# A change to a kernel

A Trainium2 kernel in raw Bass. Each change is traced through the code before it is run; then its result is given, and at the end why.

## The inputs

From the reference program:

~~~python
D_MODEL = 1024
BATCH = 1
SEQ = 256
DEPTH = 2
N_MIXERS = 2
N_GLA_LAYERS = (DEPTH + 1) // 2
N_DIFF_LAYERS = DEPTH // 2
RMS_EPS = 1e-6
GLA_HEADS = 4
GLA_DK = D_MODEL // 2 // GLA_HEADS
GLA_DV = D_MODEL // GLA_HEADS
GLA_GATE_RANK = 16
GLA_TAU = 16.0
GLA_CHUNK = 64
GLA_QK = GLA_HEADS * GLA_DK
GLA_V = GLA_HEADS * GLA_DV
GLA_IN = 2 * GLA_QK + 2 * GLA_V + GLA_GATE_RANK
DIFF_HEADS = D_MODEL // 128
DIFF_DH = 64
DIFF_DV = 2 * DIFF_DH
DIFF_QK = 2 * DIFF_HEADS * DIFF_DH
DIFF_VW = DIFF_HEADS * DIFF_DV
DIFF_IN = 2 * DIFF_QK + DIFF_VW
ROPE_DIMS = DIFF_DH // 4
ROPE_THETA = 500000.0
Q_BLOCK = 128
PEER_HEADS = 8
PEER_NKEYS = 128
PEER_N_EXPERTS = PEER_NKEYS * PEER_NKEYS
PEER_DKEY = 128
PEER_TOPK = 16
PEER_TOKEN_BLOCK = 128
kernel_name = "hybrid_gla_diffattn_peer"
_drawn_inputs = setup_inputs
def setup_inputs(seed: int = 0) -> dict:
    key = jax.random.key(seed)
    ks = jax.random.split(key, 24)
    f32 = jnp.float32
    D = D_MODEL
    def nrm(k, shape, scale):
        return jax.random.normal(k, shape, f32) * scale
    x = jax.random.normal(ks[0], (BATCH, SEQ, D), f32)
    positions = jnp.broadcast_to(jnp.arange(SEQ, dtype=jnp.int32)[None, :], (BATCH, SEQ))
    return {
        "x": x,
        "positions": positions,
        "norm_mix": 1.0 + nrm(ks[1], (DEPTH, D), 0.02),
        "norm_ffn": 1.0 + nrm(ks[2], (DEPTH, D), 0.02),
        "norm_final": 1.0 + nrm(ks[3], (D,), 0.02),
        "gla_w_in": nrm(ks[4], (N_GLA_LAYERS, D, GLA_IN), D ** -0.5),
        "gla_w_gate_up": nrm(ks[5], (N_GLA_LAYERS, GLA_GATE_RANK, GLA_QK), GLA_GATE_RANK ** -0.5),
        "gla_b_gate": nrm(ks[6], (N_GLA_LAYERS, GLA_QK), 0.1),
        "gla_norm": 1.0 + nrm(ks[7], (N_GLA_LAYERS, GLA_HEADS, GLA_DV), 0.02),
        "gla_w_out": nrm(ks[8], (N_GLA_LAYERS, GLA_V, D), GLA_V ** -0.5),
        "diff_w_in": nrm(ks[9], (N_DIFF_LAYERS, D, DIFF_IN), D ** -0.5),
        "diff_lambda_q1": nrm(ks[10], (N_DIFF_LAYERS, DIFF_DH), 0.1),
        "diff_lambda_k1": nrm(ks[11], (N_DIFF_LAYERS, DIFF_DH), 0.1),
        "diff_lambda_q2": nrm(ks[12], (N_DIFF_LAYERS, DIFF_DH), 0.1),
        "diff_lambda_k2": nrm(ks[13], (N_DIFF_LAYERS, DIFF_DH), 0.1),
        "diff_norm": 1.0 + nrm(ks[14], (N_DIFF_LAYERS, DIFF_HEADS, DIFF_DV), 0.02),
        "diff_w_out": nrm(ks[15], (N_DIFF_LAYERS, DIFF_VW, D), DIFF_VW ** -0.5),
        "peer_w_query": nrm(ks[16], (DEPTH, D, PEER_HEADS * 2 * PEER_DKEY), D ** -0.5),
        "peer_sub_keys": nrm(ks[17], (DEPTH, PEER_HEADS, 2, PEER_NKEYS, PEER_DKEY), PEER_DKEY ** -0.5),
        "peer_u": nrm(ks[18], (DEPTH, PEER_N_EXPERTS, D), D ** -0.5),
        "peer_v": nrm(ks[19], (DEPTH, PEER_N_EXPERTS, D), PEER_HEADS ** -0.5),
    }
def setup_inputs(seed=0):
    import zlib
    import numpy as np
    out = dict(_drawn_inputs(seed))
    spreads = {}
    factors = {'norm_final': 3.006, 'diff_lambda_q1': 6.422, 'diff_norm': 3.406}
    for name, (base, spread) in spreads.items():
        noise = np.random.default_rng([zlib.crc32(name.encode()), seed]).standard_normal(out[name].shape)
        drawn = base * np.exp(spread * noise) if base else spread * noise
        out[name] = __import__('jax').numpy.asarray(drawn.astype(out[name].dtype))
    for name, factor in factors.items():
        out[name] = (out[name] * factor).astype(out[name].dtype)
    return out
~~~

## The kernel

This version passes the check below. Parts that the changes do not touch are left out, as marked.

~~~python
import math
from contextlib import ExitStack
import numpy as np
import concourse.bass as bass
from concourse import mybir
P = 128
D = 1024
KD = D // P
SEQ = 256
NT = SEQ // P
EPS = 1e-6
NEG = -3.0e38
# ... lines 13 to 15 left out
DH, DDH, DDV = 8, 64, 128
ROPE, THETA = 16, 500000.0
PH, NK, TOPK = 8, 128, 16
HP = 2 * PH
SLOTS = PH * TOPK
PICKS = NT * SLOTS
NEXP = NK * NK
DIAGS = 8
LIST = 2 * TOPK
LISTS = SLOTS // LIST
TILES = 2 * NT
ROWS = TILES * SLOTS
FILL_NS = 1000
START = (0, 128, 256, 384)
BASE = (134, 262)
FINAL = 434
LANDED = 4
APART = 2
AHEAD = 7
TICKS = ROWS + LANDED + 4
IN_T, IN_STEP, TURN = 5, 0.65, 1.5
# ... lines 37 to 42 stand in the diff
FFN_T = OUT_END[1] + 1
# ... lines 44 to 55 stand in the diff
UNITS = (("q", 0), ("q", 1), ("k", 0), ("k", 1), ("v", 0), ("v", 1), ("r", 0), ("r", 1), ("v", 2), ("out", 0),
         ("out", 1), ("query", 0), ("v", 3), ("scores", 0), ("r", 2), ("r", 3), ("out", 2), ("out", 3), ("query", 1), ("scores", 1), ("query", 2),
# ... lines 58 to 64 stand in the diff
SUM_T = [n + LANDED + SUM_LAG for n in range(ROWS)]
WBLK = KD * 512
A_Q, A_K, A_V, A_R, A_HX, A_KEYT = 24576, 25600, 26624, 28672, 28672, 30720
A_WQ = 8192
A_AT, A_ST, A_KN = (2560, 0), (3072, 512, 1536), 4096
A_QRY, A_SC = 2560, (3072, 3584, 0, 512)
A_HN, A_CAND, A_EQ = 26624, 28672, 29184
A_FIRST = (28928, 29440)
L_GG, L_TS, L_TI, L_TIF, L_BS, L_BP, L_PAF, L_IJ, L_SM, L_END = 0, 256, 320, 384, 448, 480, 512, 576, 640, 644
# ... lines 74 to 86 left out
ROW = 2 * D
# ... lines 88 to 90 left out
def homes():
    home, turn, before, last, used = [], [], [], {}, {}
    for n in range(ROWS):
        if n < len(FIRST):
            at = FIRST[n]
        elif n < SLOTS:
            at = EARLY[(n - len(FIRST)) % len(EARLY)]
        else:
            at = LATE[(n - SLOTS) % len(LATE)]
# ... lines 100 to 106 left out
SUMMED = [n for n in range(ROWS) if n not in ADDED]
# ... lines 108 to 111 left out
def trunk_kernel(nc, x, x_t, gains_t, positions, norm_ffn, norm_final,
# ... lines 113 to 116 left out
    i32, u32 = mybir.dt.int32, mybir.dt.uint32
    ALU, ACT, AX = mybir.AluOpType, mybir.ActivationFunctionType, mybir.AxisListType
    ctx = ExitStack()
    with ctx:
# ... lines 121 to 123 left out
        def S(name):
            if name not in sems:
                sems[name] = ctx.enter_context(nc.semaphore(name))
            return sems[name]
        arena = sb("arena", [P, 32768])
        h = sb("h", [P, NT, D])
        hnT = sb("hnT", [P, NT, KD, P])
        raw = sb("raw", [P, 4, D])
# ... lines 132 to 135 left out
        hrows = sb("hrows", [P, NT, D])
        gains = sb("gains", [P, 52])
        stat = sb("stat", [P, 66])
        gate_up = hrows[0:GRANK, 1, 0:GH * GDK]
        gate_low = hrows[0:GRANK, 1, GH * GDK:GH * GDK + SEQ]
        pos_i = sb("pos_i", [P, NT], i32)
        w_glr = sb("w_glr", [P, KD, GRANK])
        g_e3 = sb("g_e3", [P, D])
        work = sb("work", [P, 8 * D])
# ... lines 145 to 157 left out
        ST_SS, ST_V, ST_Y, ST_T, ST_DEC, ST_Y0 = 0, 8, 16, 24, 32, 64
# ... lines 159 to 163 left out
        def x1(unit, off=0, n=D):
            return work[:, unit * D + off:unit * D + off + n]
# ... lines 166 to 180 left out
        def u_row(n):
            return pair(n)[:, 0:D]
        def v_row(n):
            return pair(n)[:, D:ROW]
# ... lines 185 to 192 left out
        def _(sp):
# ... lines 194 to 203 left out
            sp.dma_start(hrows[:, 1, :], norm_ffn[0].rearrange("(a n) -> a n", a=1).broadcast_to([P, D])
# ... lines 205 to 214 left out
            sp.dma_start(ar(A_GAIN, D), norm_ffn[1].rearrange("(a n) -> a n", a=1).broadcast_to([P, D])
                         ).then_inc(S("gffn1_loaded"), 16)
            def load_halves(m, first, w, blocks):
                for j in range(2 * blocks):
                    n = HALVES * m + first + j
                    if n == 0:
                        sp.wait_ge(S("listed"), NT * LISTS)
                    if n % HALVES in KEPT:
                        if m:
                            continue
                        if KEPT[n] in EARLY:
                            sp.wait_ge(S("v_used"), summed_to(max(p for p in range(SLOTS) if HOME[p] == KEPT[n])))
# ... lines 227 to 236 left out
            sp.dma_start(ar(A_GAIN, D), norm_final.rearrange("(a n) -> a n", a=1).broadcast_to([P, D])
                         ).then_inc(S("gfinal_loaded"), 16)
            sp.wait_ge(S("out_ready"), 1)
            sp.dma_start(out[0, 0:P, :], ar(A_FINAL, D)).then_inc(S("out_stored"), 16)
            sp.wait_ge(S("out_ready"), 2)
            sp.dma_start(out[0, P:2 * P, 0:512], ar(A_FINAL + D, 512)).then_inc(S("out_stored"), 16)
# ... lines 243 to 245 left out
        def _(pool):
# ... lines 247 to 272 left out
            for n in range(ROWS - APART):
# ... lines 274 to 287 left out
                if n == SLOTS:
# ... lines 289 to 294 left out
                pool.indirect_dma_start(
                    pair(n), None, table,
                    bass.IndirectOffsetOnAxis(ap=places[:, o:o + 1].bitcast(u32), axis=0)
                    ).then_inc(S(f"pair_loaded_{HOME[n]}"), 16)
            half_rows = peer_uv.rearrange("l e (w d) -> (l e w) d", w=2)
            for n in range(ROWS - APART, ROWS):
                pool.wait_ge(S("v_used"), summed_to(BEFORE[n]))
                o = n - (ROWS - APART)
                pool.indirect_dma_start(
                    u_row(n), None, half_rows,
                    bass.IndirectOffsetOnAxis(ap=apart_u[:, o:o + 1].bitcast(u32), axis=0)
                    ).then_inc(S(f"u_loaded{n}"), 16)
            for n in range(ROWS - APART, ROWS):
                o = n - (ROWS - APART)
                pool.indirect_dma_start(
                    v_row(n), None, half_rows,
                    bass.IndirectOffsetOnAxis(ap=apart_v[:, o:o + 1].bitcast(u32), axis=0)
                    ).then_inc(S(f"pair_loaded_{HOME[n]}"), 16)
        @block.tensor
        def _(pe):
# ... lines 315 to 388 left out
            def gla_kv(n):
# ... lines 390 to 397 left out
                for hh in range(GH):
                    o = (2, 0, 0)[n] * BANK + hh * GDV
                    last = nc.tensor.matmul(
                        bank_all[:, o:o + GDV],
                        arena[r0:r0 + GCH, A_KN + (m * GH + hh) * P:A_KN + (m * GH + hh + 1) * P],
                        arena[r0:r0 + GCH, A_V + m * D + hh * GDV:A_V + m * D + (hh + 1) * GDV],
                        start=True, stop=True)
                last.then_inc(S("kv_done"), 1)
            def gla_out(m):
# ... lines 407 to 411 left out
                for hh in range(GH):
                    o = 2 * BANK + hh * GDV
                    nc.tensor.matmul(bank_all[:, o:o + GDV], ar(A_AT[m] + hh * P, P), ar(A_V + m * D + hh * GDV, GDV),
# ... lines 415 to 423 left out
            def o_transposes(m):
# ... lines 425 to 427 left out
                for k in range(KD):
# ... lines 429 to 431 left out
                    last = nc.tensor.transpose(bank_all[:, c:c + P], ar(A_R + m * D + k * P, P), ident[:])
# ... lines 433 to 450 left out
            def query(m, b, beside=None):
# ... lines 452 to 455 left out
                for g in range(4):
                    for k in range(KD):
                        if n in QUERY_T:
                            at(QUERY_T[n] + query_ticks(n) * (KD * g + k + 1) / (4 * KD))
                        last = nc.tensor.matmul(dst[:, g * P:(g + 1) * P], query_block(b)[:, k * 512 + g * P:k * 512 + (g + 1) * P],
                                                ar(A_HN + m * D + k * P, P), start=(k == 0), stop=(k == KD - 1))
# ... lines 462 to 473 left out
            def expert_sum(n):
                tile = n // SLOTS
                if n % SLOTS == 0 and tile >= NT:
# ... lines 477 to 482 left out
                for half in range(2):
                    last = nc.tensor.matmul(bank(2 * (tile % NT) + half),
                                            diags[:, slot * P:(slot + 1) * P],
                                            v_row(n)[:, half * 512:(half + 1) * 512],
                                            start=(n == SUMMED[0] or n % SLOTS == 0), stop=(n % SLOTS == SLOTS - 1))
                    if n == ROWS - 1 and half == 0:
# ... lines 489 to 491 left out
            def at(t):
                nonlocal summed
                while summed < ROWS and SUM_T[summed] < int(t):
                    if summed not in ADDED:
                        expert_sum(summed)
                    summed += 1
# ... lines 498 to 516 left out
            def diff(m, t):
                def scores(n):
                    hh = n % DH
                    if n % DH:
# ... lines 521 to 529 left out
                def attn_transposes(n):
                    pe.wait_ge(S("attn_ready"), n + 1)
                    if n >= 2:
                        pe.wait_ge(S("attnT_ready"), n - 1)
                    for kt in range(m + 1):
                        last = nc.tensor.transpose(bank(2 * m + n % 2)[:, kt * P:(kt + 1) * P],
                                                   x1(X_ATT, n % 2 * 256 + kt * P, P), ident[:])
                    last.then_inc(S("attn_transposed"), 1)
                def outputs(n):
                    hh = n % DH
                    pe.wait_ge(S("attnT_ready"), n + 1)
                    for kt in range(m + 1):
                        last = nc.tensor.matmul(bank_all[:, 4 * BANK + hh * P:4 * BANK + (hh + 1) * P],
                                                x1(X_ATT, 512 + n % 2 * 256 + kt * P, P),
                                                ar(A_DV + kt * D + hh * DDV, DDV),
# ... lines 545 to 559 stand in the diff
                pe.wait_ge(S("mix_rows"), m + 1)
                if m == 0:
                    pe.wait_ge(S("scores_out"), 4 * NT)
                turn(x1(X_HX), 4, "mix_turned")
                at(t + IN_T)
                pe.wait_ge(S("mix_T"), m + 1)
                for b in range(6):
                    if b == 4:
                        at(t + IN_END[3])
                        pe.wait_ge(S("rope_ready"), 2 * m + 1)
                        turn(x1(X_Q), 6, "q_turned")
                    if b > 3:
                        pe.wait_ge(S("in1_evicted"), 6 * m + b - 1)
                    block1(t + IN_END[b] - KD * IN_STEP, bank((6, 7, 4, 5, 4, 5)[b]))
                at(t + IN_END[5])
                pe.wait_ge(S("rope_ready"), 2 * m + 2)
                pe.wait_ge(S("q_T"), m + 1)
                turn(x1(X_K), 6, "k_turned")
                at(t + ATT_T)
# ... lines 579 to 584 stand in the diff
                at(t + OUT_T + 1)
                pe.wait_ge(S("o1_T"), m + 1)
                for b in range(2):
                    block1(t + OUT_END[b] - KD * IN_STEP, bank(4 + b))
                at(t + FFN_T + 3)
                pe.wait_ge(S("ffn1_rows"), m + 1)
                turn(hrows[:, m, :], 6, "ffn1_turned")
                at(t + Q_T)
# ... lines 593 to 670 left out
            at(QUERY_T[2])
# ... lines 672 to 679 left out
            at(QUERY_T[7] + QUERY_TICKS + 2)
# ... lines 681 to 685 left out
        def _(act):
# ... lines 687 to 692 left out
            def root(n, width):
                act.wait_ge(S("mean_ready"), n)
                A(stat[:, ST_T:ST_T + width], stat[:, ST_V:ST_V + width], ACT.Sqrt).then_inc(S("root_ready"), 1)
            def hx_rows():
                act.preload_act_table(ACT.Sqrt)
                act.wait_ge(S("x0_loaded"), 16)
                A(raw[:, 0, :], h[:, 0, :], ACT.Square, accum_out=stat[:, ST_SS:ST_SS + 1]
                  ).then_inc(S("squares_summed"), 1)
                root(1, NT)
# ... lines 702 to 727 left out
            def first_scores_out(half):
                if half == 0:
                    act.wait_ge(S("scale_ready"), 3)
# ... lines 731 to 755 left out
            def squared(m):
                return ar(A_HN + D, D) if m else spare[:, 0:D]
            def o_squares(m):
                act.wait_ge(S("gla_o_done"), m + 1)
                for hh in range(GH):
                    last = A(squared(m)[:, hh * GDV:(hh + 1) * GDV],
                             bank_all[:, 2 * BANK + hh * GDV:2 * BANK + (hh + 1) * GDV], ACT.Square,
                             accum_out=stat[:, ST_SS + hh:ST_SS + hh + 1])
                last.then_inc(S("o_squares"), 1)
            def o_root(m):
                act.preload_act_table(ACT.Sqrt)
                root(2 + 2 * m, GH)
# ... lines 768 to 773 left out
            def squares2(m):
                act.wait_ge(S("out_out"), 2 * m + 2)
                A(squared(m), h[:, m, :], ACT.Square, accum_out=stat[:, ST_SS:ST_SS + 1]
                  ).then_inc(S("squares_summed"), 1)
                root(3 + 2 * m, 1)
# ... lines 779 to 784 left out
            def hn2_turned(half):
                act.wait_ge(S("hn2_transposed"), half + 1)
                A(ar(A_HN + D + half * 512, 512), bank(2 + half), ACT.Copy).then_inc(S("hn2T_ready"), 1)
# ... lines 788 to 815 left out
            def at(t):
                nonlocal ticks, acted, raised
                while ticks < int(t):
                    while raised < TILES * LISTS and needed_at(raised) <= ticks:
                        gate_exps(raised)
                        raised += 1
                    while acted < ROWS and acted + LANDED <= ticks:
                        expert_weight(acted)
                        acted += 1
                    ticks += 1
            def evicted(dst, src, done, scale=1.0):
                A(dst, src, ACT.Copy, scale=scale).then_inc(S(done), 1)
            def gained1(turned, m, b, gain, done):
                act.wait_ge(S(turned), m + 1)
                for k in range(KD):
# ... lines 831 to 840 stand in the diff
                if n >= 2:
                    act.wait_ge(S("attn_ready"), n - 1)
                for half in range(2):
                    last = A(x1(X_P, n % 2 * 512 + half * 256, w), x1(X_S, n % 2 * 512 + half * 256, w), ACT.Exp,
                             bias=stat[:, 52 + (n % 2) * 2 + half:53 + (n % 2) * 2 + half],
                             accum_out=stat[:, 56 + (n % 2) * 2 + half:57 + (n % 2) * 2 + half])
# ... lines 847 to 874 stand in the diff
                    at(t + IN_END[b])
                    act.wait_ge(S("half_used"), 24 * m + 2 * (b + 1))
                    evicted(x1((X_Q, X_K)[b // 2], b % 2 * 512, 512) if b < 4 else ar(A_DV + m * D + b % 2 * 512, 512),
                            bank((6, 7, 4, 5, 4, 5)[b]), "in1_evicted", DDH ** -0.5 if b < 2 else 1.0)
                    if b == 4:
                        act.wait_ge(S("q_turned"), m + 1)
                        evicted(x1(X_QT), bank(6, 2), "q_T")
                act.wait_ge(S("k_turned"), m + 1)
# ... lines 883 to 893 stand in the diff
                for b in range(4):
                    at(t + Q_END[b])
                    act.wait_ge(S("half_used"), 24 * m + 16 + 2 * (b + 1))
                    evicted(x1(X_QRY, b * 512, 512), bank(4 + b), "qry1_evicted")
                    at(t + Q_END[b] + (2 if b < 3 else 1))
                    act.wait_ge(S("scores1_done"), 4 * m + b + 1)
                    evicted(x1(X_SC, b * 512, 512), bank(4 + b), "sc1_evicted")
            def rows_copied():
# ... lines 902 to 946 left out
            at(QUERY_T[1] + query_ticks(1))
            query_out(1)
            scores_out(1)
            at(QUERY_T[2] + query_ticks(2))
# ... lines 951 to 954 left out
            for n in range(3, 4 * NT):
                at(QUERY_T[n] + 4)
                scores_out(n - 1)
                at(QUERY_T[n] + query_ticks(n))
                query_out(n)
            at(QUERY_T[7] + QUERY_TICKS + 2)
            scores_out(4 * NT - 1)
            for m in range(NT):
                layer1(m)
# ... lines 964 to 970 stand in the diff
            act.wait_ge(S("h_updated"), 7)
            A(x1(X_HX, 0, 512), h[:, 1, 0:512], ACT.Square, accum_out=stat[:, ST_SS:ST_SS + 1]
              ).then_inc(S("squares_summed"), 1)
            act.wait_ge(S("h_updated"), 8)
            A(x1(X_HX, 512, 512), h[:, 1, 512:1024], ACT.Square, accum_out=stat[:, ST_SS + 1:ST_SS + 2]
              ).then_inc(S("squares_summed"), 1)
            root(13, 1)
            act.wait_ge(S("last_gained"), 1)
            act.wait_ge(S("scale_ready"), 13)
            A(ar(A_FINAL + D + 512, 512), x1(X_K, 0, 512), ACT.Copy, scale=stat[:, ST_Y:ST_Y + 1]
              ).then_inc(S("last_scaled"), 1)
            act.wait_ge(S("last_scaled"), 1)
            act.dma_start(out[0, P:2 * P, 512:1024], ar(A_FINAL + D + 512, 512)).then_inc(S("last_stored"), 16)
        @block.vector
        def _(dve):
            V = nc.vector
            chain = 0
            def link(ins):
                nonlocal chain
                chain += 1
                ins.then_inc(S("dve_chain"), 1)
                dve.wait_ge(S("dve_chain"), chain)
            def rsqrt(ss, v, y, t, n, width, roots):
                V.tensor_scalar(stat[:, v:v + n], stat[:, ss:ss + n], 1.0 / width, EPS, ALU.mult, ALU.add
                                ).then_inc(S("mean_ready"), 1)
                dve.wait_ge(S("mean_ready"), roots)
                dve.wait_ge(S("root_ready"), roots)
                link(V.reciprocal(stat[:, y:y + n], stat[:, t:t + n]))
                link(V.scalar_tensor_tensor(out=stat[:, t:t + n], in0=stat[:, y:y + n], scalar=-0.5,
                                            in1=stat[:, y:y + n], op0=ALU.mult, op1=ALU.mult))
# ... lines 1001 to 1006 stand in the diff
                dve.wait_ge(S("x1_loaded"), 16)
                link(V.tensor_tensor_reduce(out=raw[:, 1, :], in0=h[:, 1, :], in1=h[:, 1, :], scale=1.0,
                                            scalar=0.0, op0=ALU.mult, op1=ALU.add,
                                            accum_out=stat[:, ST_SS + 1:ST_SS + 2]))
                dve.wait_ge(S("squares_summed"), 1)
                rsqrt(ST_SS, ST_V, ST_Y, ST_T, NT, D, 1)
                dve.wait_ge(S("ident_ready"), 1)
                for m in range(NT):
                    V.tensor_scalar(ar(A_HX + m * P, P), ident[:], stat[:, ST_Y + m:ST_Y + m + 1], None, ALU.mult
# ... lines 1016 to 1026 left out
            def gla_z():
                dve.wait_ge(S("gate_done"), 1)
                for hh in range(GH):
                    last = V.tensor_scalar(g_z[:, hh * SEQ:(hh + 1) * SEQ], bank_all[:, hh * SEQ:(hh + 1) * SEQ],
                                           gains[:, G_BG + hh:G_BG + hh + 1], None, ALU.add)
                last.then_inc(S("z_ready"), 1)
            def gla_ones():
                link(V.memset(g_ones, 1.0))
                link(V.memset(chunked(g_ones)[:, :, 0], 0.0))
            def gla_scan():
                dve.wait_ge(S("z_ready"), 1)
                dve.wait_ge(S("ln_ready"), 1)
                link(V.scalar_tensor_tensor(out=g_z, in0=g_z, scalar=0.0, in1=g_t, op0=ALU.min, op1=ALU.subtract))
                link(V.tensor_tensor_scan(g_cum, g_ones, g_z, 0.0, ALU.mult, ALU.add))
# ... lines 1041 to 1055 left out
            def gla_causal():
                for m in range(NT):
                    link(V.memset(ar(A_AT[m], GH * P), 0.0))
                dve.wait_ge(S("const"), 3)
                for m in range(NT):
                    dve.wait_ge(S("aT_done"), m + 1)
                    for hh in range(GH):
                        last = V.copy_predicated(ar(A_AT[m] + hh * P, P), causalT[:].bitcast(i32),
                                                 bank_all[:, (m * GH + hh) * P:(m * GH + hh + 1) * P])
                    last.then_inc(S("aT_ready"), 1)
            def gla_state(n):
# ... lines 1067 to 1071 left out
                for hh in range(GH):
                    last = V.scalar_tensor_tensor(
                        out=ar(A_ST[n] + hh * GDV, GDV), in0=ar(A_ST[n - 1] + hh * GDV, GDV),
                        scalar=stat[:, ST_DEC + hh * NCH + n:ST_DEC + hh * NCH + n + 1],
                        in1=bank_all[:, hh * GDV:(hh + 1) * GDV], op0=ALU.mult, op1=ALU.add)
                last.then_inc(S("states_ready"), 1)
            def o_rows(m):
                dve.wait_ge(S("o_squares"), m + 1)
                rsqrt(ST_SS, ST_V, ST_Y, ST_T, GH, GDV, 2 + 2 * m)
                for hh in range(GH):
                    o = ar(A_R + m * D + hh * GDV, GDV)
                    if hh % 2 == 0:
                        dve.wait_ge(S("r_out"), 2 * m + hh // 2 + 1)
                    last = V.scalar_tensor_tensor(
                        out=o, in0=bank_all[:, 2 * BANK + hh * GDV:2 * BANK + (hh + 1) * GDV],
                        scalar=stat[:, ST_Y + hh:ST_Y + hh + 1], in1=o, op0=ALU.mult, op1=ALU.mult)
# ... lines 1088 to 1095 left out
            def add_out(m, half):
# ... lines 1097 to 1099 left out
                V.tensor_tensor(hs, hs, bank(unit_bank("out", n)), ALU.add).then_inc(S("out_out"), 1)
            def hn2_rows(m):
                y = ST_Y if m else ST_Y0
                dve.wait_ge(S("squares_summed"), 2 + m)
                rsqrt(ST_SS, ST_V, y, ST_T, 1, D, 3 + 2 * m)
# ... lines 1105 to 1115 left out
            inv = [float(np.float32(THETA) ** np.float32(-i / ROPE)) for i in range(0, ROPE, 2)]
            two_pi = 2 * math.pi
            c1 = 6.28125
            c2 = float(np.float32(np.round((two_pi - c1) * 2 ** 20) / 2 ** 20))
            c3 = float(np.float32(two_pi - c1 - c2))
# ... lines 1121 to 1123 left out
            def angles():
                dve.wait_ge(S("pos_loaded"), 16)
                link(V.tensor_copy(early[:, posf:posf + NT], pos_i[:]))
# ... lines 1127 to 1129 left out
                link(last)
            def reduced(s):
                r, k, a = rt[:, 16 * s:16 * s + 16], early[:, kk + 16 * s:kk + 16 * s + 16], early[:, ang:ang + 16]
                link(V.tensor_scalar(k, a, 1 / two_pi, 0.25 * s, ALU.mult, ALU.add))
                link(V.tensor_scalar(k, k, magic, None, ALU.add))
                link(V.tensor_scalar(k, k, magic, None, ALU.subtract))
                link(V.scalar_tensor_tensor(out=r, in0=k, scalar=-c1, in1=a, op0=ALU.mult, op1=ALU.add))
                link(V.scalar_tensor_tensor(out=r, in0=k, scalar=-c2, in1=r, op0=ALU.mult, op1=ALU.add))
                link(V.scalar_tensor_tensor(out=r, in0=k, scalar=-c3, in1=r, op0=ALU.mult, op1=ALU.add))
                link(V.tensor_scalar(r, r, math.pi / 2 * s, 3.1415925, ALU.add, ALU.min))
                link(V.tensor_scalar(r, r, -3.1415925, None, ALU.max))
                if s:
                    V.memset(rt[:, 32:64], 0.0).then_inc(S("angles_ready"), 1)
            def lam_dots():
                dve.wait_ge(S("lam_loaded"), 64)
                for s in range(2):
                    link(V.tensor_tensor_reduce(out=early[:, 512:576], in0=early[:, 256 + 128 * s:320 + 128 * s],
                                                in1=early[:, 320 + 128 * s:384 + 128 * s], scale=1.0, scalar=0.0,
                                                op0=ALU.mult, op1=ALU.add, accum_out=stat[:, 48 + s:49 + s]))
                V.memset(stat[:, 60:61], 0.0).then_inc(S("lam_dots"), 1)
            def minus_lambda():
                dve.wait_ge(S("lam_exps"), 1)
                link(V.tensor_tensor(stat[:, 61:62], stat[:, 50:51], stat[:, 51:52], ALU.subtract))
                link(V.tensor_scalar(stat[:, 61:62], stat[:, 61:62], lam_init, -1.0, ALU.add, ALU.mult))
            def rope(src, m):
# ... lines 1155 to 1162 left out
                link(V.tensor_tensor(t[3], a, cs(0), ALU.mult))
                V.tensor_tensor(a, t[0], t[1], ALU.subtract)
                V.tensor_tensor(b, t[2], t[3], ALU.add).then_inc(S("rope_ready"), 1)
            def diff(m, t):
                w, first = (m + 1) * P, m * DH
                def mask_and_max(n):
# ... lines 1169 to 1177 left out
                    V.tensor_tensor(s2[:, :, m * P:w], p2[:, :, m * P:w], mask, ALU.add
# ... lines 1179 to 1182 left out
                def combined(n):
                    bf = n % 2
                    dve.wait_ge(S("exp_ready"), n + 1)
                    if n > first:
                        dve.wait_ge(S("attn_ready"), n)
                    link(V.reciprocal(stat[:, 62:64], stat[:, 56 + 2 * bf:58 + 2 * bf]))
                    link(V.tensor_tensor(stat[:, 63:64], stat[:, 63:64], stat[:, 61:62], ALU.mult))
                    second = x1(X_P, bf * 512 + 256, w)
                    link(V.tensor_scalar(second, second, stat[:, 63:64], None, ALU.mult))
                    if n >= 2:
                        dve.wait_ge(S("attn_transposed"), n - 1)
# ... lines 1194 to 1209 stand in the diff
                                           stat[:, ST_Y + hh:ST_Y + hh + 1], 1.0 - lam_init, ALU.mult, ALU.mult)
                last.then_inc(S("o1_rows"), 1)
            def mix_rows(m):
                t = BASE[m]
                at(t + 2 * m)
# ... lines 1215 to 1221 stand in the diff
                at(BASE[m] + IN_END[2 * s + 1] + 1)
                dve.wait_ge(S("in1_evicted"), 6 * m + 2 * s + 2)
                rope((X_Q, X_K)[s], m)
# ... lines 1225 to 1230 stand in the diff
                    hs = h[:, m, b * 512:(b + 1) * 512]
# ... lines 1232 to 1238 stand in the diff
                                       ).then_inc(S("ffn1_rows"), 1)
            steps = 0
            def step(ins):
                nonlocal steps
                steps += 1
                ins.then_inc(S("search_step"), 1)
            def ordered():
                dve.wait_ge(S("search_step"), steps)
            def dot(n):
                if n < ROWS - APART:
                    wait_landed(dve, n)
                else:
                    dve.wait_ge(S(f"u_loaded{n}"), 16)
                o = n % PICKS
                normed = hrows[:, o // SLOTS, :]
                if n >= ROWS - SLOTS:
                    dve.wait_ge(S("rows_copied"), 1)
                    normed = bank(6, 2)
                V.tensor_tensor_reduce(out=u_row(n), in0=u_row(n), in1=normed, scale=1.0,
                                       scalar=0.0, op0=ALU.mult, op1=ALU.add, accum_out=dots[:, o:o + 1]
                                       ).then_inc(S("u_dotted"), 1)
            def added(n):
                if added_to(n) > 1:
                    dve.wait_ge(S("v_added"), added_to(n) - 1)
                dve.wait_ge(S("weighted"), n + 1)
                o = n % PICKS
                V.scalar_tensor_tensor(out=h[:, 0, :], in0=v_row(n), scalar=weights[:, o:o + 1], in1=h[:, 0, :],
                                       op0=ALU.mult, op1=ALU.add).then_inc(S("v_added"), 1)
            ticks = settled = 0
            def at(t):
                nonlocal ticks, settled
                while ticks < int(t):
                    if 0 <= ticks - LANDED < ROWS:
                        dot(ticks - LANDED)
                    if ticks == ADD_T[0]:
                        add_out(1, 0)
                    if ticks == ADD_T[1]:
                        add_out(1, 1)
                    if ticks == HN2_T:
                        hn2_rows(1)
                    for n in ADDED:
                        if SUM_T[n] == ticks:
                            added(n)
                    while settled < TILES * LISTS and max(needed_at(settled) + GATE_LAG, SETTLE_FIRST) <= ticks:
                        settle(settled)
                        settled += 1
                    ticks += 1
            def tops(off, half):
                return ls(off, 4 * TOPK).rearrange("p (h q k) -> p h q k", h=2, q=2)[:, :, half, :]
            def search(tile, b):
                t = SEARCH[tile * LISTS + b]
                at(t)
                first = tile % NT * SLOTS + b * LIST
# ... lines 1292 to 1297 left out
                def two_rounds(n, ns, src, top, idx):
                    for r in range(2):
                        for kind in range(3 if r == 0 else 2):
                            for j in range(n):
# ... lines 1302 to 1307 left out
                                if j == n - 1:
                                    step(last)
                            used(n * ns)
                            ordered()
                if tile < NT:
                    dve.wait_ge(S("scores_out"), tile * LISTS + b + 1)
                    sc, cand, e = scores_of(b), ar(A_CAND, 2 * 256), ar(A_EQ, 2 * 256)
                else:
                    dve.wait_ge(S("sc1_evicted"), tile * LISTS - 7 + b)
                    sc, cand, e = x1(X_SC, 4 * b * NK, 4 * NK), x1(X_CAND, 0, 2 * 256), x1(X_CAND, 512, 2 * 256)
                ts, ti, tif = L_TS, L_TI, L_TIF
                two_rounds(4, 260, lambda j: sc[:, j * NK:(j + 1) * NK],
                           lambda j, r: ls(ts + j * TOPK + 8 * r, 8),
                           lambda j, r: ls(ti + j * TOPK + 8 * r, 8).bitcast(u32))
                step(V.tensor_copy(ls(tif, 4 * TOPK), ls(ti, 4 * TOPK).bitcast(u32)))
                s1 = tops(L_TS, 0).unsqueeze(3).broadcast_to([P, 2, TOPK, TOPK])
                s2 = tops(L_TS, 1).unsqueeze(2).broadcast_to([P, 2, TOPK, TOPK])
                step(V.tensor_tensor(cand.rearrange("p (h a b) -> p h a b", h=2, a=TOPK), s1, s2, ALU.add))
                used(800)
                ordered()
                bs, bp, gg = L_BS, L_BP, L_GG + first
                two_rounds(2, 410, lambda j: cand[:, j * 256:(j + 1) * 256],
                           lambda j, r: ls(bs + j * TOPK + 8 * r, 8),
                           lambda j, r: ls(bp + j * TOPK + 8 * r, 8).bitcast(u32))
# ... lines 1332 to 1336 left out
                pu = ls(bp, LIST).bitcast(u32)
                V.tensor_scalar(ls(pa, LIST).bitcast(u32), pu, 4, None, ALU.logical_shift_right)
                step(V.tensor_scalar(ls(pa + LIST, LIST).bitcast(u32), pu, 15, None, ALU.bitwise_and))
                used(600)
                ordered()
                step(V.tensor_copy(ls(paf, 2 * LIST), ls(pa, 2 * LIST).bitcast(u32)))
                e3 = e.rearrange("p (s k) -> p s k", k=TOPK)
                e4 = e.rearrange("p (h s k) -> p h s k", h=2, s=TOPK)
                for half in range(2):
                    ordered()
                    step(V.tensor_tensor(e3, ls(paf + half * LIST, LIST).unsqueeze(2).broadcast_to([P, LIST, TOPK]),
# ... lines 1348 to 1350 left out
                    step(V.tensor_tensor(e4, e4, tops(L_TIF, half).unsqueeze(2).broadcast_to([P, 2, TOPK, TOPK]),
# ... lines 1352 to 1354 left out
                    step(V.tensor_reduce(ls(ij + half * LIST, LIST), e3, AX.X, ALU.add))
                    used(600)
                ordered()
                step(V.tensor_scalar(ls(ij, LIST), ls(ij, LIST), float(NK), float(tile // NT * NEXP), ALU.mult, ALU.add))
                ordered()
                if first + LIST == PICKS and tile == TILES - 1:
                    step(V.tensor_tensor(twice, ls(ij + LIST - APART, APART), ls(ij + 2 * LIST - APART, APART), ALU.add))
                    ordered()
                    step(V.tensor_scalar(apart_u.bitcast(i32), twice, 2.0, 0.0, ALU.mult, ALU.add))
                    step(V.tensor_scalar(apart_v.bitcast(i32), twice, 2.0, 1.0, ALU.mult, ALU.add))
                    ordered()
                V.tensor_tensor(places[:, first:first + LIST].bitcast(i32), ls(ij, LIST), ls(ij + LIST, LIST),
                                ALU.add).then_inc(S("listed"), 1)
            def first_search(j):
# ... lines 1369 to 1371 left out
                def two_rounds(row, src, top, idx):
                    for r in range(2):
                        for kind in range(3 if r == 0 else 2):
                            for i in row:
                                t8, i8 = ls(top + i * TOPK + 8 * r, 8), ls(idx + i * TOPK + 8 * r, 8).bitcast(u32)
# ... lines 1377 to 1382 left out
                            step(last)
# ... lines 1384 to 1386 left out
                step(V.tensor_copy(ls(tif, 2 * TOPK), ls(L_TI + 2 * j * TOPK, 2 * TOPK).bitcast(u32)))
                step(V.tensor_tensor(cand.rearrange("p (a b) -> p a b", a=TOPK),
                                     ls(ts, TOPK).unsqueeze(2).broadcast_to([P, TOPK, TOPK]),
                                     ls(ts + TOPK, TOPK).unsqueeze(1).broadcast_to([P, TOPK, TOPK]), ALU.add))
# ... lines 1391 to 1397 left out
                pu = ls(bp, TOPK).bitcast(u32)
                V.tensor_scalar(ls(L_PA, TOPK).bitcast(u32), pu, 4, None, ALU.logical_shift_right)
                step(V.tensor_scalar(ls(L_PA + TOPK, TOPK).bitcast(u32), pu, 15, None, ALU.bitwise_and))
                ordered()
                step(V.tensor_copy(ls(L_PAF, 2 * TOPK), ls(L_PA, 2 * TOPK).bitcast(u32)))
# ... lines 1403 to 1405 left out
                step(V.tensor_tensor(e3, ls(L_PAF, 2 * TOPK).unsqueeze(2).broadcast_to([P, 2 * TOPK, TOPK]),
                                     iota[:].unsqueeze(1).broadcast_to([P, 2 * TOPK, TOPK]), ALU.is_equal))
                ordered()
                step(V.tensor_tensor(e4, e4, ls(tif, 2 * TOPK).rearrange("p (q k) -> p q k", q=2).unsqueeze(2)
                                     .broadcast_to([P, 2, TOPK, TOPK]), ALU.mult))
                ordered()
                step(V.tensor_reduce(ls(L_IJ, 2 * TOPK), e3, AX.X, ALU.add))
                ordered()
                step(V.tensor_scalar(ls(L_IJ, TOPK), ls(L_IJ, TOPK), float(NK), 0.0, ALU.mult, ALU.add))
                ordered()
                V.tensor_tensor(places[:, c:c + TOPK].bitcast(i32), ls(L_IJ, TOPK), ls(L_IJ + TOPK, TOPK),
                                ALU.add).then_inc(S(("first_listed", "listed")[j]), 1)
            def settle(n):
# ... lines 1419 to 1421 left out
                step(V.tensor_reduce(ls(sm, 2), g3, AX.X, ALU.add))
                ordered()
                step(V.reciprocal(ls(sm + 2, 2), ls(sm, 2)))
# ... lines 1425 to 1427 left out
            def add_experts(tile):
                m = tile % NT
                dve.wait_ge(S("v_used"), summed_to((tile + 1) * SLOTS - 1))
                if tile == 0 and ADDED:
                    dve.wait_ge(S("v_added"), len(ADDED))
                for half in range(2):
                    hs = h[:, m, half * 512:(half + 1) * 512]
                    V.tensor_tensor(hs, hs, bank(2 * m + half), ALU.add).then_inc(S("h_updated"), 1)
            def final(m):
                add_experts(NT + m)
                dve.wait_ge(S("squares_summed"), 8 + m)
                rsqrt(ST_SS, ST_V, ST_Y, ST_T, 1, D, 12 + m)
                dve.wait_ge(S("gfinal_loaded"), 16)
                V.scalar_tensor_tensor(out=ar(A_FINAL + m * D, D), in0=h[:, m, :], scalar=stat[:, ST_Y:ST_Y + 1],
                                       in1=ar(A_GAIN, D), op0=ALU.mult, op1=ALU.mult).then_inc(S("out_ready"), 1)
            def final_rows():
                dve.wait_ge(S("half_summed"), 1)
                V.tensor_tensor(h[:, 1, 0:512], h[:, 1, 0:512], bank(2), ALU.add).then_inc(S("h_updated"), 1)
                dve.wait_ge(S("v_used"), summed_to(ROWS - 1))
                V.tensor_tensor(h[:, 1, 512:1024], h[:, 1, 512:1024], bank(3), ALU.add).then_inc(S("h_updated"), 1)
# ... lines 1448 to 1452 left out
                link(V.tensor_tensor(stat[:, ST_SS:ST_SS + 1], stat[:, ST_SS:ST_SS + 1], stat[:, ST_SS + 1:ST_SS + 2], ALU.add))
                rsqrt(ST_SS, ST_V, ST_Y, ST_T, 1, D, 13)
                V.scalar_tensor_tensor(out=ar(A_FINAL + D, 512), in0=h[:, 1, 0:512],
                                       scalar=stat[:, ST_Y:ST_Y + 1], in1=ar(A_GAIN, 512),
# ... lines 1457 to 1503 left out
            for b in range(LISTS):
# ... lines 1505 to 1513 left out
_OUTS = [((1, SEQ, D), "float32")]
# ... lines 1515 to 1545 left out
~~~

## The check

Each version is built for the chip and then run in the instruction-level simulator with its race detector on. The run must end, and the outputs must be finite and agree with the reference within bounds. A version can fail by a data race, a semaphore race, a deadlock, NaN or inf, wrong values, a read of memory that it has not written, or a refusal by the build. The simulator fills memory that was never written with NaN and refuses most reads of bytes that still belong to an earlier tile.

## Change 1, to the kernel above

~~~diff
--- before.py
+++ after.py
@@ -37,6 +37,7 @@
 HEAD = 3
 IN_END = [IN_T + KD * IN_STEP * (b + 1) + (TURN if b > 3 else 0) for b in range(6)]
 ATT_T = IN_END[5] + TURN
+LAG = (1, 2)
 NORM_O = ATT_T + (DH + 1) * HEAD + 1
 OUT_T = NORM_O + 3
 OUT_END = [OUT_T + 1 + KD * IN_STEP * (b + 1) for b in range(2)]
@@ -44,12 +45,13 @@
 Q_T, Q_STEP = FFN_T + 4.5, 0.3
 Q_END = [Q_T + 4 * KD * Q_STEP * (b + 1) for b in range(4)]
 SEARCH_T, PAIR_T = Q_END[0] + 3, 16
-SEARCH = [0, 17, 34, 52, 66, 84, 100, 112] + [t + SEARCH_T + PAIR_T * b for t in BASE for b in range(LISTS)]
+SEARCH = [0, 17, 39, 54, 70, 86, 101, 113] + [t + SEARCH_T + PAIR_T * b for t in BASE for b in range(LISTS)]
+SEARCH[12:] = [t + HEAD for t in SEARCH[12:]]
 SEARCH[10], SEARCH[11] = BASE[1] + 2, BASE[1] + IN_END[1] + 2
 GATE_LAG, SETTLE_FIRST = 4, 5
 FIVE_T = 13
 ADD_T, HN2_T = (8, 13), 15
-QUERY_T, QUERY_TICKS = {1: 11, 2: 20, 3: 28, 4: 42, 5: 57, 6: 74, 7: 90}, 14
+QUERY_T, QUERY_TICKS = {1: 13, 2: 20, 3: 34, 4: 49, 5: 64, 6: 80, 7: 96}, 14
 TURN2_T = 24
 EARLY_T = 6
 O_BANK = (6, 2)
@@ -58,7 +60,7 @@
          ("query", 3), ("scores", 2), ("query", 4), ("scores", 3), ("query", 5), ("scores", 4),
          ("query", 6), ("scores", 5), ("query", 7), ("scores", 6), ("scores", 7))
 def query_ticks(n):
-    return 4 if n <= 2 else QUERY_TICKS
+    return 4 if n == 1 else QUERY_TICKS
 def needed_at(n):
     return START[n // LISTS] + n % LISTS * LIST
 SUM_LAG = 2
@@ -545,15 +547,16 @@
                                                 start=(kt == 0), stop=(kt == m))
                     last.then_inc(S("diff_o_done"), 1)
                 first = m * DH
-                for k in range(DH + 2):
+                lag = LAG[m]
+                for k in range(DH + lag + 1):
                     at(t + HEAD * k)
                     if k < DH:
                         scores(first + k)
-                    if k >= 2:
-                        outputs(first + k - 2)
+                    if k > lag:
+                        outputs(first + k - lag - 1)
                     at(t + HEAD * k + 1)
-                    if 1 <= k <= DH:
-                        attn_transposes(first + k - 1)
+                    if 0 <= k - lag < DH:
+                        attn_transposes(first + k - lag)
             def layer1(m):
                 t = BASE[m]
                 at(t + 3)
@@ -579,6 +582,7 @@
                 pe.wait_ge(S("in1_evicted"), 6 * m + 6)
                 pe.wait_ge(S("k_T"), m + 1)
                 diff(m, t + ATT_T)
+                t += HEAD * m
                 at(t + OUT_T)
                 pe.wait_ge(S("o1_rows"), m + 1)
                 turn(x1(X_O), 6, "o1_turned")
@@ -831,10 +835,9 @@
                     last = A(x1(X_T, k * P, P), bank_all[:, b * BANK + k * P:b * BANK + (k + 1) * P], ACT.Copy,
                              scale=gains[:, gain + k:gain + k + 1])
                 last.then_inc(S(done), 1)
-            def squares1(n, m):
+            def squares1(m):
                 A(x1(X_HX), h[:, m, :], ACT.Square, accum_out=stat[:, ST_SS:ST_SS + 1]
                   ).then_inc(S("squares_summed"), 1)
-                root(n, 1)
             def exps(n, m):
                 w = (m + 1) * P
                 act.wait_ge(S("max_ready"), n + 1)
@@ -847,28 +850,29 @@
                 last.then_inc(S("exp_ready"), 1)
             def diff(m, t):
                 w, first = (m + 1) * P, m * DH
-                for k in range(DH + 1):
+                lag = LAG[m]
+                for k in range(DH + lag):
                     at(t + HEAD * k + 2)
-                    if k < DH:
-                        exps(first + k, m)
-                    if k > 0:
-                        n = first + k - 1
+                    if k < DH and k % lag == lag - 1:
+                        for n in range(first + k - lag + 1, first + k + 1):
+                            exps(n, m)
+                    if k >= lag:
+                        n = first + k - lag
                         act.wait_ge(S("attn_transposed"), n + 1)
-                        if k > 2:
+                        if k > lag + 1:
                             act.wait_ge(S("diff_o_done"), n - 1)
                         evicted(x1(X_ATT, 512 + n % 2 * 256, w), bank(2 * m + n % 2)[:, 0:w], "attnT_ready")
-                at(t + HEAD * (DH + 1) + 1)
+                at(t + HEAD * (DH + lag) + 1)
                 act.wait_ge(S("diff_o_done"), first + DH)
                 for hh in range(DH):
                     last = A(x1(X_SQ, hh * DDV, DDV), bank_all[:, 4 * BANK + hh * DDV:4 * BANK + (hh + 1) * DDV],
                              ACT.Square, accum_out=stat[:, ST_SS + hh:ST_SS + hh + 1])
                 last.then_inc(S("o1_squares"), 1)
-                root(7 + 3 * m, DH)
             def layer1(m):
                 t = BASE[m]
                 at(t + 2 * m)
                 act.wait_ge(S("h_updated"), 2 * (m + 1))
-                squares1(6 + 3 * m, m)
+                squares1(m)
                 at(t + 3)
                 gained1("mix_turned", m, 4, G_MIX + KD, "mix_T")
                 for b in range(6):
@@ -883,11 +887,12 @@
                 A(ar(A_KT, DH * SEQ).rearrange("p (h k) -> p h k", k=SEQ)[:, :, m * P:(m + 1) * P],
                   bank(6, 2).rearrange("p (h k) -> p h k", k=P), ACT.Copy).then_inc(S("k_T"), 1)
                 diff(m, t + ATT_T)
+                t += HEAD * m
                 at(t + OUT_T)
                 gained1("o1_turned", m, 6, G_DIFF, "o1_T")
                 at(t + FFN_T)
                 act.wait_ge(S("out1_added"), 2 * (m + 1))
-                squares1(8 + 3 * m, m)
+                squares1(m)
                 at(t + FFN_T + 3)
                 act.wait_ge(S("ffn1_turned"), m + 1)
                 evicted(x1(X_T), bank(6, 2), "ffn1_T")
@@ -964,7 +969,8 @@
             rows_copied()
             at(FINAL)
             act.wait_ge(S("h_updated"), 6)
-            squares1(12, 0)
+            squares1(0)
+            root(12, 1)
             act.preload_act_table(ACT.Gelu)
             at(TICKS)
             act.preload_act_table(ACT.Sqrt)
@@ -1001,6 +1007,26 @@
                 link(V.tensor_tensor(stat[:, t:t + n], stat[:, t:t + n], stat[:, v:v + n], ALU.mult))
                 V.scalar_tensor_tensor(out=stat[:, y:y + n], in0=stat[:, t:t + n], scalar=1.5,
                                        in1=stat[:, y:y + n], op0=ALU.add, op1=ALU.mult).then_inc(S("scale_ready"), 1)
+                dve.wait_ge(S("scale_ready"), roots)
+            def rsqrt_alone(ss, v, y, t, n, width, roots):
+                whole = stat[:, t:t + n].bitcast(i32)
+                V.tensor_scalar(stat[:, v:v + n], stat[:, ss:ss + n], 1.0 / width, EPS, ALU.mult, ALU.add
+                                ).then_inc(S("mean_ready"), 1)
+                dve.wait_ge(S("mean_ready"), roots)
+                link(V.tensor_scalar(stat[:, t:t + n].bitcast(u32), stat[:, v:v + n].bitcast(u32), 1, None,
+                                     ALU.logical_shift_right))
+                V.tensor_scalar(stat[:, y:y + n].bitcast(i32), whole, -1.0, float(0x5f3759df), ALU.mult, ALU.add
+                                ).then_inc(S("root_ready"), 1)
+                dve.wait_ge(S("root_ready"), roots)
+                for step in range(3):
+                    link(V.scalar_tensor_tensor(out=stat[:, t:t + n], in0=stat[:, y:y + n], scalar=-0.5,
+                                                in1=stat[:, y:y + n], op0=ALU.mult, op1=ALU.mult))
+                    link(V.tensor_tensor(stat[:, t:t + n], stat[:, t:t + n], stat[:, v:v + n], ALU.mult))
+                    last = V.scalar_tensor_tensor(out=stat[:, y:y + n], in0=stat[:, t:t + n], scalar=1.5,
+                                                  in1=stat[:, y:y + n], op0=ALU.add, op1=ALU.mult)
+                    if step < 2:
+                        link(last)
+                last.then_inc(S("scale_ready"), 1)
                 dve.wait_ge(S("scale_ready"), roots)
             def hx_rows():
                 link(V.memset(ar(A_HX + NT * P, P), 1.0))
@@ -1194,16 +1220,17 @@
                     V.scalar_tensor_tensor(out=x1(X_ATT, bf * 256, w), in0=x1(X_P, bf * 512, w), scalar=stat[:, 62:63],
                                            in1=second, op0=ALU.mult, op1=ALU.add
                                            ).then_inc(S("attn_ready"), 1)
-                for k in range(DH + 1):
+                lag = LAG[m]
+                for k in range(DH + lag):
                     at(t + HEAD * k)
-                    if k > 0:
-                        combined(first + k - 1)
+                    if k >= lag:
+                        combined(first + k - lag)
                     at(t + HEAD * k + 1)
                     if k < DH:
                         mask_and_max(first + k)
-                at(t + HEAD * (DH + 1) + 2)
+                at(t + HEAD * (DH + lag) + 2)
                 dve.wait_ge(S("o1_squares"), m + 1)
-                rsqrt(ST_SS, ST_V, ST_Y, ST_T, DH, DDV, 7 + 3 * m)
+                rsqrt_alone(ST_SS, ST_V, ST_Y, ST_T, DH, DDV, 7 + 3 * m)
                 for hh in range(DH):
                     last = V.tensor_scalar(x1(X_O, hh * DDV, DDV),
                                            bank_all[:, 4 * BANK + hh * DDV:4 * BANK + (hh + 1) * DDV],
@@ -1215,7 +1242,7 @@
                 add_experts(m)
                 at(t + 1)
                 dve.wait_ge(S("squares_summed"), 4 + 2 * m)
-                rsqrt(ST_SS, ST_V, ST_Y, ST_T, 1, D, 6 + 3 * m)
+                rsqrt_alone(ST_SS, ST_V, ST_Y, ST_T, 1, D, 6 + 3 * m)
                 V.tensor_scalar(x1(X_HX), h[:, m, :], stat[:, ST_Y:ST_Y + 1], None, ALU.mult
                                 ).then_inc(S("mix_rows"), 1)
             def turned(m, s):
@@ -1225,6 +1252,7 @@
             def attended(m):
                 t = BASE[m]
                 diff(m, t + ATT_T)
+                t += HEAD * m
                 for b in range(2):
                     at(t + OUT_END[b])
                     dve.wait_ge(S("half_used"), 24 * m + 14 + 2 * b)
@@ -1232,7 +1260,7 @@
                     V.tensor_tensor(hs, hs, bank(4 + b), ALU.add).then_inc(S("out1_added"), 1)
                 at(t + FFN_T + 1)
                 dve.wait_ge(S("squares_summed"), 5 + 2 * m)
-                rsqrt(ST_SS, ST_V, ST_Y, ST_T, 1, D, 8 + 3 * m)
+                rsqrt_alone(ST_SS, ST_V, ST_Y, ST_T, 1, D, 8 + 3 * m)
                 dve.wait_ge(S("gffn1_loaded"), 16)
                 V.scalar_tensor_tensor(out=hrows[:, m, :], in0=h[:, m, :], scalar=stat[:, ST_Y:ST_Y + 1],
                                        in1=ar(A_GAIN, D), op0=ALU.mult, op1=ALU.mult
~~~

### Trace

1. Diff inventory, in order.
- `LAG = (1, 2)`: pipeline distance in layer 1 attention, per token tile.
- `SEARCH` retimed, entries 12 to 15 three ticks later. `QUERY_T` is retimed, and `query_ticks(2)` goes from 4 to 14.
- PE `diff`: trips, `outputs` and `attn_transposes` shifted by `lag`. PE `layer1`: `t += HEAD * m`.
- ACT: `squares1` loses its `root`; `diff` batches `exps` by `lag`, shifts evictions and drops `root(7 + 3 * m, DH)`. `layer1` gets `t += HEAD * m`. `root(12, 1)` becomes explicit.
- DVE: new `rsqrt_alone` on `stat`, with semaphores `mean_ready`, `root_ready`, `scale_ready`. `combined` is shifted, and `attended` gets the shift of `t`.

2. Early timing. Do scores reach each search at its new tick? ACT runs `scores_out(n - 1)` at `QUERY_T[n] + 4`: n=3 gives 38 against search 39; n=4 gives 53 against 54; n=5 gives 68 against 70; n=6 gives 84 against 86; n=7 gives 100 against 101. The last runs at 96+14+2=112 against 113. `query_out(1)` is at 13+4=17, equal to `SEARCH[1]`. All precede their searches, and list 2 (row 64, dotted at tick 68) follows search 39.

3. PE `diff`, m=0, lag 1. Trips are `range(10)`, outputs from k=2, transposes k=1..8: identical to before. ACT has `k % 1 == 0`, one `exps` per trip. Unchanged.

4. `diff`, m=1, lag 2, first=8. Are the two-deep buffers kept safe?
- DVE k=0,1: masks 8, 9. ACT k=1: `exps(8)`, `exps(9)`, waiting `max_ready` 9 and 10, `attn_ready` 7 and 8; m=0 already gave 8.
- DVE k=2: `combined(8)` waits `exp_ready` 9, then mask 10 reuses buffer 0, whose reader `exps(8)` is finished.
- ACT k=3: `exps(10)` waits `attn_ready` 9 and `exps(11)` waits 10. DVE k=3 gives 10 before mask 11, and `combined(9)` needs only `exp_ready` 10. No cycle.
- PE k=2 transposes 8; PE k=3 outputs 8 after ACT k=2 evicts it. ACT k=4 evicts n=10 after `diff_o_done` 9, which is `outputs(8)`, the last reader of that half of `X_ATT`.
- Last: PE k=10 runs `outputs(15)` at t+30, ACT squares at t+31, DVE normalises at t+32.
The waits inside `scores` and the start of `mask_and_max` are left out; the visible order is consistent.

5. `rsqrt_alone`. Is it legal and numerically sound? The shift works on u32 raw bits. Then `whole` is read as int32, converted to fp32, multiplied by -1 and added to 0x5f3759df, and stored as int32. The Trainium skill says integer operands are converted and exact only below 2^24, so low bits round. That perturbs only the starting guess, which three Newton steps refine. Every dependent pair has `link` or a semaphore wait, as the skill's VectorE page requires of a same-engine read after write.

6. Semaphore counts. Removed roots are 6 to 11, and `rsqrt_alone` takes exactly 6, 7, 8, 9, 10, 11, incrementing `root_ready` itself. DVE's earlier wait on `root_ready` 5 orders ACT's fifth increment before DVE's sixth. ACT's `root(12, 1)` waits `mean_ready` 12. Counts match.

7. The m=1 shift. What lies at its far end? Constants: `IN_END[5]` = 5 + 31.2 + 1.5 = 37.7; `ATT_T` = 39.2; `NORM_O` = 67.2; `OUT_T` = 70.2; `OUT_END[1]` = 81.6; `FFN_T` = 82.6; `Q_T` = 87.1; `Q_END[3]` = 87.1 + 38.4 = 125.5. `BASE[1]` stays 262 and `START[3]` stays 384.
ACT's last calls in `layer1(1)` were `at(387.5)` and `at(388.5)`, so ticks through 387. They are now `at(390.5)` and `at(391.5)`, so ticks through 389 and then 390.

8. What do those ticks contain? ACT's `at` runs `expert_weight(acted)` when `acted + LANDED <= ticks`. At tick 388 that is row 384. Before the change the highest row reached inside `layer1(1)` was 383; now rows 384 and 385 come inside `at(390)`, before the last query block's eviction.
DVE's `dot(384)` at tick 388 has `if n >= ROWS - SLOTS: dve.wait_ge(S("rows_copied"), 1)`, and ROWS - SLOTS = 512 - 128 = 384, so it applies.

9. Who gives `rows_copied`? ACT's function of that name is called on the line directly after the loop `for m in range(NT): layer1(m)`. Its body is left out. The call cannot simply be viewed as earlier: `dot` reads `bank(6, 2)`, and the last evictions in `layer1(1)` read `bank(4 + b)` for b up to 3, so banks 6 and 7 are still in use before then.

10. Does `expert_weight(384)` truly wait for `dot(384)`? Its body is left out. It must produce the weight that `added` and the diagonals consume, from the `dots` column that `dot(384)` fills, and `dot` increments `u_dotted` as its sole completion signal. A correct version has to wait for `dot(384)`, likely on `u_dotted` through row 384. On that reading:
- ACT inside `at(390)` waits for the dot of row 384;
- DVE, walking ticks toward search 14 at 412.7 or search 13's successor, stops at tick 388 on `rows_copied`;
- ACT would reach `rows_copied()` only after leaving that wait.
Search numbers need correction: entries 12 to 15 lie at 364.7, 380.7, 396.7 and 412.7. Entry 14 (396.7) is the DVE call that crosses tick 388.

11. Can anything break the cycle? ACT runs its stream in order, and DVE likewise, per the skill (strict FIFO). No other printed engine increments `rows_copied`. The old stop at tick 388 excluded row 384 by exactly one tick, so moving `t` by 3 crosses the edge on every schedule.

12. Remaining places. Searches for tile 3 at 364.7 and 380.7 precede dots at 388 and 420, and the score eviction at 363.7 precedes the first. No fault there.

13. Weighing. Attention buffers, the new inverse root and the counts close. The fault found is certain on all schedules if `expert_weight` waits for its own dot, which data flow demands: ACT waits for DVE's row 384 while DVE waits for ACT's copy behind it. The forecast is a deadlock near tick 388. The remaining doubt is in the two unseen bodies.

Verdict before the run: it deadlocks (chance of passing: 12 in 100).

### Result

The version deadlocked.

~~~text
DeadlockException: Deadlock detected!
simulate(): machine quiescent with 15 timeline(s) still parked — deadlock:
  Core 0: ACT waits for DVE, DVE waits for ACT.
  Core 0: ACT is stuck at I-9130 (Activation, kernel.py:807): u_dotted (Sem242) is 384 and must be >= 385. DVE I-13733 (ISA, kernel.py:1285) would add 1, but comes 1 instruction after I-12673, where DVE is stuck; 127 more instructions would a
~~~

## Trying a fix

Steps 8 to 11 found it: ACT's wait for `u_dotted` 385, at 384, is row 384's; the cut message leaves DVE's semaphore unnamed, likely `rows_copied`. ACT must finish `layer1(1)` before tick 388, so its query blocks return to their old ticks, leaving the attention shift intact.

~~~diff
--- before.py
+++ after.py
@@ -594,4 +594,5 @@
                 pe.wait_ge(S("ffn1_rows"), m + 1)
                 turn(hrows[:, m, :], 6, "ffn1_turned")
+                t -= HEAD * m
                 at(t + Q_T)
                 pe.wait_ge(S("ffn1_T"), m + 1)
@@ -897,4 +898,5 @@
                 act.wait_ge(S("ffn1_turned"), m + 1)
                 evicted(x1(X_T), bank(6, 2), "ffn1_T")
+                t -= HEAD * m
                 for b in range(4):
                     at(t + Q_END[b])
~~~

ACT's last two paces become 387.5 and 388.5, so its ticks end at 387 and row 384 waits until after `rows_copied()`. The feed-forward turn stays at 350.6, while the first query eviction is at 358.7, leaving eight ticks. Semaphore counts and searches stay. The risks are the PE's unseen query lines, which likely pace by `t`, and a value fault or race that the deadlock hid. Chance of passing: 80 in 100.

The patched version passed the check.

The run confirms that `layer1(1)` may end at tick 387 with the attention shift kept; the patched version was not run on a chip. The patch cures the cycle. It gives up the three-tick delay of tile 1's query blocks, and leaves no spare tick before 388. The cause's "must finish" is too strong: starting the `rows_copied` wait at a later row could also break the cycle. The PE hunk rests on left-out query lines, and no run tested it alone.

## Why change 1 failed

The deciding rule: an engine that owes a signal may not, before giving it, wait for work that the other engine does behind its own wait on that signal. It comes from the code plus the skill's strict FIFO for ScalarE and VectorE. Before the change the margin was exact: ACT's last pace in `layer1(1)` ended at row 383, one short of the first row that needs the copy. A chip would hang too.

The trace in hindsight. The forecast was right, by the real cause. Steps 7 to 11 decided it.

Step 2: "All precede their searches" is false for `SEARCH[1]`: both sides are at tick 17, as that step itself states; the `scores_out` wait carries the order. Step 10: "search 14 at 412.7" is false: 396.7, as corrected there. Its claim that entry 14 is the call that crosses tick 388 is not shown either: search 13 starts at 380.7 and may advance the ticks through `used`, whose body is left out; the cycle does not depend on it.

Step 4's "`combined(9)` needs only `exp_ready` 10" is false: the code also waits `attn_ready` 9 and `attn_transposed` 8. The first comes from `combined(8)` and the second from tile 0, so there is still no cycle.

Step 10 inferred the wait in the unseen `expert_weight`; the message confirms it. The message also puts DVE's stuck instruction directly before the `u_dotted` increment and says that DVE waits for ACT; in `dot` the wait in that place is the one on `rows_copied`. Step 9 relied on the unseen body of `rows_copied`; the result agrees. Steps 4 to 6 on buffers, numerics and counts are supported by the pass of the patched version, which keeps those lines.

To carry over. When one engine's tick schedule is shifted by a constant, recount the last row its catch-up loop reaches before each signal it still owes, and compare that with the first row for which the other engine waits on that signal.
